# A change to a kernel

A Trainium2 kernel in raw Bass. Each change is traced through the code before it is run; then its result is given, and at the end why.

## The inputs

From the reference program:

~~~python
D_MODEL = 1024
BATCH = 1
SEQ = 2048
DEPTH = 2
DEC_BATCH = 8
DEC_SEQ = 4
PAST_LEN = 4096
PAGE_SIZE = 128
HEAD_DIM = 128
H_A = 4
H_B = 4
H_C = 4
H_D = 4
W_A = H_A * HEAD_DIM
W_B = H_B * HEAD_DIM
W_C = H_C * HEAD_DIM
W_D = H_D * HEAD_DIM
CONV_W = 4
CHUNK = 64
Q_BLOCK = 128
D_BRANCHES = ((128, 1), (512, 4), (2048, 16))
D_WIN_MAX = 2048
RET_DECAY_EXP0 = 5.0
ALIBI_MAX_BIAS = 8.0
FORGET_BIAS_INIT = 3.0
EPS = 1e-6
N_EVEN = (DEPTH + 1) // 2
N_ODD = DEPTH // 2
EVEN_SPLITS = (W_A, W_A, W_A, W_A, H_A, H_A, W_B, W_B, W_B, W_B)
ODD_SPLITS = (W_C, W_C, W_C, W_C, H_C, W_D, W_D, W_D, W_D)
EVEN_IN = 4 * W_A + 2 * H_A + 4 * W_B
ODD_IN = 4 * W_C + H_C + 4 * W_D
kernel_name = 'hybrid_deltanet_retention_fox_dilated_step'
F32 = jnp.float32
~~~

The reference program's inputs, by name, type and shape:

~~~text
x_prompt: float32 [1, 2048, 1024]
x_sample: float32 [8, 4, 1024]
cache_fox_k: float32 [320, 1, 128, 4, 128]
cache_fox_v: float32 [320, 1, 128, 4, 128]
cache_fox_logf: float32 [320, 1, 128, 4]
page_table: int32 [8, 32]
cache_win_k: float32 [1, 8, 2048, 4, 128]
cache_win_v: float32 [1, 8, 2048, 4, 128]
state_delta: float32 [1, 8, 4, 128, 128]
state_delta_conv: float32 [1, 8, 3, 1536]
state_ret: float32 [1, 8, 4, 128, 128]
norm_even: float32 [1, 1024]
w_in_even: float32 [1, 1024, 4104]
conv_w: float32 [1, 4, 1536]
a_log: float32 [1, 4]
dt_bias: float32 [1, 4]
a_norm: float32 [1, 128]
b_norm: float32 [1, 512]
w_out_even: float32 [1, 1024, 1024]
norm_odd: float32 [1, 1024]
w_in_odd: float32 [1, 1024, 4100]
c_q_norm: float32 [1, 128]
c_k_norm: float32 [1, 128]
f_bias: float32 [1, 4]
d_q_norm: float32 [1, 128]
d_k_norm: float32 [1, 128]
w_out_odd: float32 [1, 1024, 1024]
~~~

## The kernel

This version passes the check below. Parts that the changes do not touch are left out, as marked.

~~~python
from contextlib import ExitStack
import numpy as np
import concourse.bass as bass
from concourse import mybir
from concourse.alu_op_type import AluOpType as ALU
F32 = mybir.dt.float32
I32 = mybir.dt.int32
ACT = mybir.ActivationFunctionType
X = mybir.AxisListType.X
P = 128
D_MODEL = 1024
KT = D_MODEL // P
T = 2048
TILES = T // P
B = 8
L = 4
TS = B * L
NT = T + TS
CH = 416
NC = NT // CH
H = 4
HD = H * P
G = 4
PAGE = 128
NPG = 32
NPHYS = 320
WBUF = 2048
WT = 7
# ... lines 29 to 34 left out
def shape_constants():
# ... lines 36 to 68 left out
    rows = window_rows().reshape(WT, P)
# ... lines 70 to 74 left out
    names, cols, at = {}, [], 0
# ... lines 76 to 80 left out
    pack = np.concatenate(cols, 1)
# ... lines 82 to 109 left out
def clear(nc, sems):
    with nc.Block() as block:
        @block.gpsimd
        def _(pool):
            for s in sems[0::5]:
                pool.sem_clear(s)
        @block.vector
        def _(dve):
            for s in sems[1::5]:
                dve.sem_clear(s)
        @block.scalar
        def _(act):
            for s in sems[2::5]:
                act.sem_clear(s)
        @block.sync
        def _(sp):
            for s in sems[3::5]:
                sp.sem_clear(s)
        @block.tensor
        def _(pe):
            for s in sems[4::5]:
                pe.sem_clear(s)
class Chip:
    pass
def load_tokens(nc, k, io):
    with ExitStack() as c:
        sem = lambda n: c.enter_context(nc.semaphore(n))
# ... lines 137 to 203 left out
def token_norms(nc, k, io):
    with ExitStack() as c:
        sem = lambda n: c.enter_context(nc.semaphore(n))
        squared, added, summed, logged, rooted = sem("squared"), sem("added"), sem("summed"), sem("logged_x"), sem("rooted")
        w_loaded, w_scaled = sem("w_loaded_first"), sem("w_scaled_first")
# ... lines 209 to 246 left out
def row_gates_even(nc, k, io):
    with ExitStack() as c:
        sem = lambda n: c.enter_context(nc.semaphore(n))
        w_loaded, w_zero, w_scaled = sem("gw_loaded"), sem("gw_zero"), sem("gw_scaled")
# ... lines 251 to 254 left out
        rows = c.enter_context(nc.sbuf_tensor("rows", [36, NT], F32))
# ... lines 256 to 340 left out
def project_head(nc, k, io, c, branch, h, dst):
    sem = lambda n: c.enter_context(nc.semaphore(f"{n}_{branch}"))
    w_loaded, w_scaled, proj_ready, proj_taken = sem("w_loaded"), sem("w_scaled"), sem("proj_ready"), sem("proj_taken")
# ... lines 344 to 372 left out
        last = pe.matmul(k.ps[SUMS + n][:, 0:CH], k.c("ones"), src[:, n * CH:(n + 1) * CH], start=True, stop=True)
# ... lines 374 to 380 left out
        self.eng, self.sem, self.n = eng, sem, 0
# ... lines 382 to 385 left out
def head_A(nc, k, io, h):
    with ExitStack() as c:
        sbuf = lambda n, s: c.enter_context(nc.sbuf_tensor(n, s, F32))[:]
        sem = lambda n: c.enter_context(nc.semaphore(n))
        raw = sbuf("raw", [P, 3, 3 + T + B * 7])
        g_row, g_exp, g_tile = sbuf("g_row", [P, NT]), sbuf("g_exp", [P, G * P]), sbuf("g_tile", [P, TILES + B])
        grp, more, kept = k.w, sbuf("grp", [P, 8, G * P]), k.qd[:, 0:4 * G * P].rearrange("p (m n) -> p m n", m=4)
# ... lines 393 to 400 left out
        S = sbuf("S", [P, 2, P])
# ... lines 402 to 594 left out
        def _(dve):
# ... lines 596 to 666 left out
            for gi, (t0, ng, w) in enumerate(groups):
# ... lines 668 to 674 left out
                row = g_row[0:w, t0:t0 + ng * w].rearrange("p (g n) -> p g n", g=ng)
# ... lines 676 to 694 left out
                def others():
                    kt = lambda ap: v3(ap, P)
# ... lines 697 to 725 left out
                take([cp(NTr, SUM), lambda h2, half: dve.tensor_tensor(part(X0, half), made(SUM, h2, half), hmask("ident", half), ALU.add)])
# ... lines 727 to 867 left out
def head_B(nc, k, io, h):
    with ExitStack() as c:
        sbuf = lambda n, s: c.enter_context(nc.sbuf_tensor(n, s, F32))[:]
        sem = lambda n: c.enter_context(nc.semaphore(n))
# ... lines 872 to 1071 left out
def output_projection(nc, k, io, layer):
    with ExitStack() as c:
        sem = lambda n: c.enter_context(nc.semaphore(f"{n}_{layer}"))
        wout = c.enter_context(nc.sbuf_tensor(f"wout{layer}", [P, KT, D_MODEL], F32))[:]
        o = k.big[:, 0:2 * KT * CH].rearrange("p (s k n) -> p s k n", s=2, k=KT)
        wo_loaded, o_loaded = [sem(f"wo_loaded{m}") for m in range(KT)], [sem("o_loaded0"), sem("o_loaded1")]
        w_loaded, w_scaled = sem("w_loaded_next"), sem("w_scaled_next")
        load_weights, scale_weights = head_weights(k, io, "C", 0, w_loaded, w_scaled)
        y_made, y_added = sem("y_made"), sem("y_added")
# ... lines 1081 to 1086 left out
        def _(sp):
            for m in range(KT):
                sp.dma_start(wout[:, :, m * P:(m + 1) * P], w.rearrange("(k p) n -> p k n", p=P)[:, :, m * P:(m + 1) * P]).then_inc(wo_loaded[m], 16)
# ... lines 1090 to 1096 left out
        def _(pe):
# ... lines 1098 to 1102 left out
            for n in range(NC):
                pe.wait_ge(o_loaded[n % 2], 16 * (n // 2 + 1))
                for m in range(KT):
                    at = n * KT + m
                    if n == 0:
                        pe.wait_ge(wo_loaded[m], 16)
# ... lines 1109 to 1113 left out
                    last.then_inc(y_made, 1)
# ... lines 1115 to 1119 left out
        def _(dve):
            def add_square(at):
# ... lines 1122 to 1125 left out
                else:
                    dve.wait_ge(sq_added, at)
                    dve.tensor_tensor(total[:, n, :], total[:, n, :], sq[:, at % 2, :], ALU.add).then_inc(sq_added, 1)
            for n in range(NC):
                for m in range(KT):
                    at = n * KT + m
                    dve.wait_ge(y_made, at + 1)
                    x = k.xT[:, m, n * CH:(n + 1) * CH]
                    dve.tensor_tensor(x, x, k.ps[at % 4][:, 0:CH], ALU.add).then_inc(y_added, 1)
# ... lines 1135 to 1139 left out
        def _(act):
# ... lines 1141 to 1143 left out
            for n in range(2):
                act.dma_start(o[:, n], io.scr_o[:, :, n * CH:(n + 1) * CH].rearrange("k p n -> p k n")).then_inc(o_loaded[n], 16)
            for n in range(NC):
# ... lines 1147 to 1155 left out
                if n + 2 < NC:
                    act.wait_ge(y_made, (n + 1) * KT)
                    act.dma_start(o[:, n % 2], io.scr_o[:, :, (n + 2) * CH:(n + 3) * CH].rearrange("k p n -> p k n")).then_inc(o_loaded[n % 2], 16)
# ... lines 1159 to 1163 left out
def row_gates_odd(nc, k, io):
    with ExitStack() as c:
        sem = lambda n: c.enter_context(nc.semaphore(n))
        w_loaded, w_scaled = sem("fw_loaded"), sem("fw_scaled")
        row_ready, row_taken = sem("f_row_ready"), sem("f_row_taken")
        a_step, d_step = sem("f_act"), sem("f_dve")
        turned, cols_ready, stored = sem("f_turned"), sem("f_cols"), sem("f_stored")
        w = c.enter_context(nc.sbuf_tensor("fw", [P, KT, 4], F32))
        rows = c.enter_context(nc.sbuf_tensor("frows", [4, NT], F32))
# ... lines 1173 to 1176 left out
        def _(sp):
            sp.dma_start(w[:, :, :], io.w_in_odd[0].rearrange("(k p) c -> p k c", p=P)[:, :, 2048:2052]).then_inc(w_loaded, 16)
# ... lines 1179 to 1185 left out
        def _(dve):
            dve.memset(one[:, :], 1.0)
            dve.wait_ge(w_loaded, 16)
# ... lines 1189 to 1194 left out
            dve.tensor_scalar(rows[:, :], rows[:, :], k.small[0:4, 2:3], 0.0, ALU.add, ALU.min).then_inc(d_step, 1)
            dve.wait_ge(d_step, 1)
            dve.tensor_tensor(rows[:, :], rows[:, :], tmp[:, :], ALU.subtract).then_inc(d_step, 1)
            dve.wait_ge(d_step, 2)
            dve.tensor_tensor_scan(tmp[:, 0:T], one[:, :], rows[:, 0:T], 0.0, ALU.mult, ALU.add).then_inc(d_step, 1)
# ... lines 1200 to 1204 left out
        def _(act):
            act.wait_ge(row_taken, NC)
            act.activation(tmp[:, :], rows[:, :], ACT.Abs, bias=k.small[0:4, 2:3]).then_inc(a_step, 1)
# ... lines 1208 to 1228 left out
def head_attention(nc, k, io, h, branch):
    with ExitStack() as c:
        sbuf = lambda n, s: c.enter_context(nc.sbuf_tensor(f"{n}{branch}", s, F32))[:]
        sem = lambda n: c.enter_context(nc.semaphore(f"{n}_{branch}"))
# ... lines 1233 to 1235 left out
        sc = sbuf("sc", [P, 2, T])
# ... lines 1237 to 1245 left out
        keep = k.foxs if fox else k.wins
# ... lines 1247 to 1252 left out
        s = {n: sem(n) for n in names}
# ... lines 1254 to 1264 left out
        def _(sp):
# ... lines 1266 to 1276 left out
            else:
                for dst, ap in ((io.out_win_k_sample, ktok), (io.out_win_v_sample, vtok)):
                    for b in range(B):
                        sp.dma_start(dst[0, b, WBUF - L:WBUF, bass.ds(h, 1), :].rearrange("l o d -> l (o d)"), ap[b * L:(b + 1) * L, TILES, :]).then_inc(s["stored"], 16)
# ... lines 1281 to 1289 left out
        def _(pe):
# ... lines 1291 to 1345 left out
            def turn_output(i):
# ... lines 1347 to 1349 left out
                pe.transpose(k.ps[6 + i % 2][:, P:2 * P], otok[:, i % 2, :], k.c("ident")).then_inc(s["o_turned"], 1)
# ... lines 1351 to 1366 left out
        def _(dve):
# ... lines 1368 to 1390 left out
            def soften(i, ch):
# ... lines 1392 to 1396 left out
                dve.tensor_tensor_reduce(slots[i % 3][:, j * P:j * P + n], k.ps[ch][:, 0:n], bias[:, at:at + n], 1.0, -3e38,
                                         ALU.add, ALU.max, cmax[:, i % 3, ch:ch + 1]).then_inc(s["scores_kept"], 1)
# ... lines 1399 to 1428 left out
        def _(act):
# ... lines 1430 to 1444 left out
            for i in range(TILES):
                if i + 1 < TILES:
                    soft(i + 1)
                for ch in range(2, n_chunks[i]):
                    at = first[i] + ch
                    n = in_chunk(i, ch) * P
                    act.wait_ge(s["wt_made"], at + 1)
                    act.copy(wt[:, at % 2, 0:n], k.ps[4 + at % 2][:, 0:n]).then_inc(s["wt_kept_s"], 1)
    clear(nc, w_sems + list(s.values()))
# ... lines 1454 to 1461 stand in the diff
PV_ITEMS = ITEMS + 2
PV_FIRST = 4
TURN_FIRST = 32
# ... lines 1465 to 1471 stand in the diff
    with ExitStack() as c:
        sbuf = lambda n, s: c.enter_context(nc.sbuf_tensor(n, s, F32))[:]
# ... lines 1474 to 1506 stand in the diff
        s = {n: sem(n) for n in names}
        block = c.enter_context(nc.Block())
        kf, vf = io.cache_fox_k.rearrange("n o t h d -> n t (o h d)"), io.cache_fox_v.rearrange("n o t h d -> n t (o h d)")
# ... lines 1510 to 1516 stand in the diff
                return src[b, 512 * i:512 * (i + 1), :].rearrange("(g r) c -> g r c", r=16)[:, 0:4, :]
            return src[b, 1536 + P * (i - 3):1536 + P * (i - 2), :]
        def page_value(q):
            return q if q < NPG else q - 1
        @block.sync
        def _(sp):
            for it in range(B * ITEMS):
                b, p = divmod(it, ITEMS)
                if p < NPG:
                    page = page_of(k, sp, b, p)
                if it >= RING:
                    sp.wait_ge(s["k_turned"], it - RING + 1)
                src = kf[bass.ds(page, 1)].rearrange("o t c -> (o t) c") if p < NPG else window_tile(kw, b, p - NPG)
                sp.dma_start(kring[:, it % RING, :], src).then_inc(k_loaded[it % RING], 16)
        @block.gpsimd
        def _(pool):
            for blk in range(2):
                pool.indirect_dma_start(lf_pages[:, blk, :], None, io.cache_fox_logf.rearrange("n o t h -> n (o t h)"),
                                        bass.IndirectOffsetOnAxis(ap=k.pages_col[:, blk:blk + 1], axis=0)).then_inc(s["lf_loaded"], 16)
            def load_weights(half):
                for i in range(4):
                    m = 4 * half + i
                    if half:
# ... lines 1540 to 1549 stand in the diff
            pool.dma_start(scr_x, x_tokens).then_inc(s["x_stored"], 16)
# ... lines 1551 to 1565 stand in the diff
                    for t in range(4 * (b - 5), 4 * (b - 4)):
                        pool.wait_ge(s["y_taken"], 2 * (t + 1))
                        pool.dma_start(io.out_y_prompt[0, t * P:(t + 1) * P, :], yrow[:, t % 2, :]).then_inc(y_stored[t % 2], 16)
# ... lines 1569 to 1575 stand in the diff
        @block.tensor
        def _(pe):
            def prepare():
                pe.matmul(k.ps[6][0:TS, 0:H], k.c("s_prefix")[0:TS, :], k.logf_cols[0:TS, TILES, :], start=True, stop=True).then_inc(s["prefix"], 1)
                for f, keep in enumerate((k.foxs, k.wins)):
                    for hh in range(H):
                        last = pe.matmul(k.ps[2 + f][0:TS, hh * TS:(hh + 1) * TS], keep[:, 1, hh, :], keep[:, 0, hh, :], start=True, stop=True)
                    last.then_inc(s["dot"], 1)
                for half in range(2):
                    for j in range(4):
                        last = pe.transpose(k.ps[half][0:TS, j * P:(j + 1) * P], k.xT[:, 4 * half + j, T:NT], k.c("ident"))
                    last.then_inc(s["x_turned"], 1)
                pe.wait_ge(s["lf_loaded"], 32)
                for blk in range(2):
# ... lines 1590 to 1626 stand in the diff
                pe.transpose(k.ps[6][0:GR, 256:384], mx[:, f, :], k.c("ident")).then_inc(s["max_turned"], 1)
            def spread_maxima(b, f):
                pe.wait_ge(s["max_diag"], 2 * b + f + 1)
                pe.matmul(k.ps[6][:, 384:384 + GR], k.c("ones")[0:GR, :], mdiag[:, f, :], start=True, stop=True).then_inc(s["max_made"], 1)
            def weigh(b, q):
# ... lines 1632 to 1639 stand in the diff
                else:
                    at = ITEMS * b + page_value(q)
# ... lines 1642 to 1648 stand in the diff
                pe.wait_ge(s["sums_ready"], 2 * b + f + 1)
                if 2 * b + f:
# ... lines 1651 to 1668 stand in the diff
                t, half = divmod(i, 2)
                pe.wait_ge(s["y_added"], min(4 * (6 + t // 4), 4 * BLOCKS))
                if i:
                    pe.wait_ge(s["y_taken"], i)
                for j in range(4):
                    last = pe.transpose(k.ps[7][:, j * P:(j + 1) * P], k.xT[:, 4 * half + j, t * P:(t + 1) * P], k.c("ident"))
# ... lines 1675 to 1705 stand in the diff
                            weigh(b - 1, q)
                if b < BLOCKS and p < 32:
                    project(b, p)
                if b >= 5 and p >= TURN_FIRST:
                    turn_tokens(8 * (b - 5) + p - TURN_FIRST)
                    if p == ITEMS - 1:
                        turn_tokens(8 * (b - 5) + 7)
            output(B - 1, 1)
            pe.wait_ge(s["res_done"], 2 * B)
            pe.wait_ge(s["left_loaded"], 64)
            for j in range(KT):
                for strip in range(4):
# ... lines 1718 to 1730 stand in the diff
            def new_scores():
                dve.memset(sc, -BIG)
                dve.wait_ge(s["prefix"], 1)
                dve.tensor_scalar(col, k.ps[6][0:TS, 0:H], -1.0, None, ALU.mult).then_inc(s["negated"], 1)
                dve.wait_ge(s["dot"], 2)
                dve.wait_ge(s["negated"], 1)
                dve.tensor_tensor(k.snew[:, 0], k.ps[2][0:TS, 0:P].rearrange("p (h t) -> p h t", h=H), repeat(col, 2, TS), ALU.add).then_inc(s["centred"], 1)
                dve.tensor_tensor(k.snew[:, 1], k.ps[3][0:TS, 0:P].rearrange("p (h t) -> p h t", h=H),
                                  k.c("s_window")[0:TS, :].rearrange("p (h t) -> p h t", h=H), ALU.add)
                dve.wait_ge(s["centred"], 1)
                d.after(dve.tensor_tensor(k.snew[:, 0], k.snew[:, 0], repeat(k.c("s_bias")[0:TS, :], 1, H), ALU.add))
                dve.engine_nop().then_inc(s["snew_ready"], 1)
            def forget_sums(blk):
                dve.wait_ge(s["lf_turned"], blk + 1)
                d.after(dve.tensor_copy(lft[:, blk, :], k.ps[4 + blk]))
                for hh in range(H):
                    at = slice(hh * P, (hh + 1) * P)
                    last = dve.tensor_tensor_scan(pre[:, blk, at], k.c("page_reset"), lft[:, blk, at], 0.0, ALU.mult, ALU.add)
# ... lines 1749 to 1770 stand in the diff
            def spread(b, f):
                dve.wait_ge(s["max_turned"], 2 * b + f + 1)
                d.after(dve.tensor_reduce(mrow[:, f:f + 1], k.ps[6][0:GR, 256:384], X, ALU.max))
                dve.tensor_scalar(mdiag[:, f, :], k.c("ident")[0:GR, 0:GR], mrow[:, f:f + 1], None, ALU.mult).then_inc(s["max_diag"], 1)
            def shift(b, f):
                dve.wait_ge(s["max_made"], 2 * b + f + 1)
                n = parts[f].stop - parts[f].start
                dve.tensor_tensor(pr[:, b % 2, parts[f], :], sc[:, parts[f], :], repeat(k.ps[6][:, 384:384 + GR], 1, n), ALU.subtract).then_inc(s["shifted"], 1)
            def sums(b, f):
                dve.wait_ge(s["exp_done"], 2 * b + f + 1)
# ... lines 1781 to 1794 stand in the diff
            def add(b, unit):
                dve.wait_ge(s["y_made"], 4 * b + unit + 1)
                x = k.xT[:, 4 * (b // 4) + unit, (b % 4) * SPAN:(b % 4 + 1) * SPAN]
                dve.tensor_tensor(x, x, k.ps[7], ALU.add).then_inc(s["y_added"], 1)
            new_scores()
            for blk in range(2):
# ... lines 1801 to 1863 stand in the diff
                act.wait_ge(s["shifted"], 2 * b + f + 1)
                act.activation(pr[:, b % 2, parts[f], :], pr[:, b % 2, parts[f], :], ACT.Exp).then_inc(s["exp_done"], 1)
            def take_tokens(i):
                t, half = divmod(i, 2)
                act.wait_ge(s["y_turned"], i + 1)
                if t >= 2:
                    act.wait_ge(y_stored[t % 2], 16 * (t // 2))
                act.copy(yrow[:, t % 2, half * 512:(half + 1) * 512], k.ps[7]).then_inc(s["y_taken"], 1)
            for half in range(2):
# ... lines 1873 to 1891 stand in the diff
                if b >= 5 and p >= TURN_FIRST:
# ... lines 1893 to 1899 stand in the diff
        k = Chip()
        width = io.c_pack.shape[1]
        k.xT, k.rstd = sb("xT", [P, KT, NT]), sb("rstd", [P, NT])
        k.pack = sb("pack", [P, width])
        k.c = lambda n: k.pack[:, const_names[n][0]:const_names[n][0] + const_names[n][1]]
        k.big = sb("big", [P, 4 * NT + KT * 4 * P + NT])
        k.qkvz = k.big[:, 0:4 * NT].rearrange("p (m n) -> p m n", m=4)
        k.w = k.big[:, 4 * NT:4 * NT + KT * 4 * P].rearrange("p (k n) -> p k n", k=KT)
        k.qd = k.big[:, 4 * NT + KT * 4 * P:]
# ... lines 1909 to 1911 left out
        k.vec, k.small, k.pages = sb("vec", [P, 5]), sb("small", [36, 4]), sb("pages", [1, B * NPG], I32)
        k.pages_col = sb("pages_col", [P, 2], I32)
        k.eps, k.one, k.zero = sb("eps", [P, 1]), sb("one", [P, 1]), sb("zero", [P, 324])
        k.ps4 = c.enter_context(nc.psum_tensor("ps0123", [P, 4 * 512], F32))[:]
        k.ps = [k.ps4[:, i * 512:(i + 1) * 512] for i in range(4)]
        k.ps += [c.enter_context(nc.psum_tensor(f"ps{i}", [P, 512], F32))[:] for i in range(4, 8)]
        with nc.semaphore("windows_shifted") as windows_shifted:
# ... lines 1919 to 1939 left out
                k.foxs, k.wins = sb("foxs", [P, 3, H, TS]), sb("wins", [P, 3, H, TS])
# ... lines 1941 to 2009 left out
        self.scr_o = t["scr_o"]
# ... lines 2011 to 2019 left out
def declare(nc, inputs):
# ... lines 2021 to 2024 left out
    for n, a in given.items():
        arrays[f"in_{n}"] = a
        tensors[n] = nc.dram_tensor(f"in_{n}", a.shape, mybir.dt.from_np(a.dtype), kind="ExternalInput").ap()
    for n, shape in _OUTS:
        tensors[f"out_{n}"] = nc.dram_tensor(f"out_{n}", shape, F32, kind="ExternalOutput").ap()
    tensors["scr_g"] = nc.dram_tensor("scr_g", (H, NT), F32).ap()
    tensors["scr_f"] = nc.dram_tensor("scr_f", (H, T), F32).ap()
    tensors["scr_o"] = nc.dram_tensor("scr_o", (2 * H, P, NT), F32).ap()
# ... lines 2033 to 2037 left out
    io, arrays, names = declare(nc, inputs)
# ... lines 2039 to 2041 left out
~~~

## The check

Each version is built for the chip and then run in the instruction-level simulator with its race detector on. The run must end, and the outputs must be finite and agree with the reference within bounds. A version can fail by a data race, a semaphore race, a deadlock, NaN or inf, wrong values, a read of memory that it has not written, or a refusal by the build. The simulator fills memory that was never written with NaN and refuses most reads of bytes that still belong to an earlier tile.

## Change 1, to the kernel above

~~~diff
--- before.py
+++ after.py
@@ -1454,8 +1454,9 @@
 RING = 4
 VRING = 8
 ITEMS = NPG + WT
-GROUPS = -(-ITEMS // G)
-FOX_GROUPS = NPG // G
+PAGES = 8
+GROUPS = -(-ITEMS // PAGES)
+FOX_GROUPS = NPG // PAGES
 GR = H * L
 SPAN = 512
 BLOCKS = 2 * T // SPAN
@@ -1465,7 +1466,7 @@
 def page_of(k, eng, b, p):
     return eng.value_load(k.pages[0:1, b * NPG + p:b * NPG + p + 1], min_val=0, max_val=NPHYS - 1)
 def in_group(g):
-    return min(G, ITEMS - G * g)
+    return min(PAGES, ITEMS - PAGES * g)
 def value_step(q):
     return PV_FIRST + q * (ITEMS - PV_FIRST) // PV_ITEMS
 def finish(nc, k, io, scr_x):
@@ -1474,33 +1475,32 @@
         sem = lambda n: c.enter_context(nc.semaphore(n))
         big = k.big
         wout = big[:, 0:4096].rearrange("p (i k n) -> p i k n", i=4, k=KT)
-        kt = big[:, 4096:8192].rearrange("p (s h t) -> p s h t", s=2, h=H)
-        o_first = big[:, 8192:12288]
-        srow = big[:, 12288:12800]
-        pr = big[:, 12800:12800 + 2 * 656].rearrange("p (s n g) -> p s n g", s=2, g=GR)
-        strips = big[:, 14112:14368]
+        kt = big[:, 4096:12288].rearrange("p (s n c) -> p s n c", s=2, n=PAGES)
+        pr = big[:, 12288:13600].rearrange("p (s n g) -> p s n g", s=2, g=GR)
+        strips = big[:, 13600:13856]
+        ov = big[:, 13856:14112].rearrange("p (f n) -> p f n", f=2)
         kring = k.rstd[:, 0:RING * HD].rearrange("p (r c) -> p r c", r=RING)
-        o_second = sbuf("o_second", [P, 4096])
-        o = [x.rearrange("p (k n) -> p k n", k=KT) for x in (o_first, o_second)]
-        wout_left = o_first.rearrange("p (i k n) -> p i k n", i=4, k=KT)
+        o_words = sbuf("o_words", [P, 4096])
+        o = o_words.rearrange("p (k n) -> p k n", k=KT)
+        wout_left = o_words.rearrange("p (i k n) -> p i k n", i=4, k=KT)
         vring = sbuf("vring", [P, VRING, HD])
         yrow = sbuf("yrow", [P, 2, D_MODEL])
-        ystrip = sbuf("ystrip", [P, 256])
-        sc = sbuf("sc_all", [P, NPG + 1 + WT + 1, GR])
-        lf_pages, fbias = sbuf("lf_pages", [P, 2, PAGE * H]), sbuf("fbias", [P, 2, HD])
+        sc = k.pack[:, 256:256 + 41 * GR].rearrange("p (n g) -> p n g", g=GR)
+        lf_pages, fbias = vring[:, 0:2, :], sbuf("fbias", [P, 2, HD])
+        srow, qrep = sbuf("srow", [P, PAGES, 4, 32]), sbuf("qrep", [P, 2, 4, H, TS])
         lft, pre, later = [yrow.rearrange("p a n -> p (a n)")[:, 0:1024].rearrange("p (a n) -> p a n", a=2),
                            yrow.rearrange("p a n -> p (a n)")[:, 1024:2048].rearrange("p (a n) -> p a n", a=2),
-                           o_second[:, 0:1024].rearrange("p (a n) -> p a n", a=2)]
-        x_tokens = o_second[0:TS, 1024:2048]
+                           vring[:, 2:4, :]]
+        x_tokens = vring[0:TS, 4:6, :].rearrange("p a n -> p (a n)")
         col = sbuf("newcol", [TS, H])
         mx, sm, rs, res = [sbuf(n, [P, 2, GR]) for n in ("mx", "sm", "rs", "res")]
-        mrow, mdiag, ov = sbuf("mrow", [GR, 2]), sbuf("mdiag", [GR, 2, GR]), sbuf("ov", [P, 2, P])
+        mrow, mdiag = sbuf("mrow", [GR, 2]), sbuf("mdiag", [GR, 2, GR])
         k_loaded = [sem(f"k_loaded{i}") for i in range(RING)]
         v_loaded = [sem(f"v_loaded{i}") for i in range(VRING)]
-        w_loaded, o_loaded, y_stored = [sem(f"wo_loaded{i}") for i in range(4)], [sem(f"op_loaded{i}") for i in range(2)], [sem(f"y_stored{i}") for i in range(2)]
+        w_loaded, y_stored = [sem(f"wo_loaded{i}") for i in range(4)], [sem(f"y_stored{i}") for i in range(2)]
         names = ["lf_loaded", "lf_turned", "later_ready", "fbias_made", "fbias_kept", "prefix", "dot", "negated", "centred", "snew_ready",
                  "x_turned", "x_kept", "x_stored", "strips_loaded", "left_loaded",
-                 "k_turned", "kt_kept_v", "kt_kept_s", "rows_made", "rows_kept", "scores_turned", "scores_taken",
+                 "o_loaded", "queries_copied", "k_turned", "rows_made", "rows_kept", "scores_turned", "scores_taken",
                  "max_cols", "max_turned", "max_diag", "max_made", "shifted", "exp_done", "sums_ready", "sums_made",
                  "v_used", "pv_made", "ov_ready", "ot_made", "res_done", "y_made", "y_added", "y_turned", "y_taken",
                  "sample_made", "sample_added", "sample_stored", "order"]
@@ -1510,7 +1510,6 @@
         kw, vw = (a[0].rearrange("b r h d -> b r (h d)") for a in (io.cache_win_k, io.cache_win_v))
         w_rows = io.w_out_odd[0].rearrange("(k p) n -> p k n", p=P)
         parts = (slice(0, NPG + 1), slice(NPG + 1, NPG + 2 + WT))
-        wait_copy = lambda eng, it: eng.wait_ge(s["kt_kept_s" if it % 2 else "kt_kept_v"], it // 2 + 1)
         slots = [(b, p) for b in range(B + 1) for p in range(ITEMS)]
         def window_tile(src, b, i):
             if i < 3:
@@ -1540,10 +1539,10 @@
                         pool.wait_ge(s["y_made"], 12 + i + 1)
                     pool.dma_start(wout[:, i], w_rows[:, :, m * P:(m + 1) * P]).then_inc(w_loaded[i], 16)
             def load_heads(blk):
-                if blk >= 2:
-                    pool.wait_ge(s["y_made"], 4 * (blk - 1))
+                if blk:
+                    pool.wait_ge(s["y_made"], 4 * blk)
                 n = blk % 4
-                pool.dma_start(o[blk % 2], io.scr_o[:, :, n * SPAN:(n + 1) * SPAN].rearrange("k p n -> p k n")).then_inc(o_loaded[blk % 2], 16)
+                pool.dma_start(o, io.scr_o[:, :, n * SPAN:(n + 1) * SPAN].rearrange("k p n -> p k n")).then_inc(s["o_loaded"], 16)
             load_weights(0)
             load_heads(0)
             pool.wait_ge(s["x_kept"], 1)
@@ -1551,15 +1550,13 @@
             pool.wait_ge(s["x_stored"], 16)
             for j in range(4):
                 pool.dma_start(strips[32 * j:32 * j + 32, :], scr_x[:, 256 * j:256 * j + 256]).then_inc(s["strips_loaded"], 16)
-            pool.wait_ge(s["fbias_made"], 2)
-            load_heads(1)
             for b in range(B + 1):
                 if b == 3:
                     load_weights(1)
-                if b + 2 < BLOCKS:
-                    load_heads(b + 2)
-                if b == 6:
-                    pool.wait_ge(s["y_made"], 4 * 7)
+                if b + 1 < BLOCKS:
+                    load_heads(b + 1)
+                if b == BLOCKS - 1:
+                    pool.wait_ge(s["y_made"], 4 * BLOCKS)
                     for i in range(4):
                         pool.dma_start(wout_left[:, i], w_rows[:, :, i * P:(i + 1) * P]).then_inc(s["left_loaded"], 16)
                 if b >= 5:
@@ -1569,7 +1566,7 @@
             pool.wait_ge(s["sample_added"], 1)
             y = io.out_y_sample.rearrange("b l d -> (b l) d")
             for j in range(4):
-                pool.dma_start(y[:, 256 * j:256 * j + 256], ystrip[32 * j:32 * j + 32, :]).then_inc(s["sample_stored"], 16)
+                pool.dma_start(y[:, 256 * j:256 * j + 256], strips[32 * j:32 * j + 32, :]).then_inc(s["sample_stored"], 16)
             pool.wait_ge(s["sample_stored"], 64)
             for i in range(2):
                 pool.wait_ge(y_stored[i], 16 * (TILES // 2))
@@ -1590,37 +1587,37 @@
                     for hh in range(H):
                         last = pe.transpose(k.ps[4 + blk][:, hh * P:(hh + 1) * P], lf_pages[:, blk, :].rearrange("p (t h) -> p h t", h=H)[:, hh, :], k.c("ident"))
                     last.then_inc(s["lf_turned"], 1)
-                pe.wait_ge(s["x_kept"], 1)
-                pe.wait_ge(s["snew_ready"], 1)
             def forget_bias():
                 for blk in range(2):
                     pe.wait_ge(s["later_ready"], blk + 1)
                     pe.matmul(k.ps[4 + blk], k.c("later"), lft[:, blk, :], start=True, stop=False)
                     pe.matmul(k.ps[4 + blk], k.c("ones"), later[:, blk, :], start=False, stop=True).then_inc(s["fbias_made"], 1)
-            def turn_keys(it):
-                pe.wait_ge(k_loaded[it % RING], 16 * (it // RING + 1))
-                if it >= 2:
-                    wait_copy(pe, it - 2)
-                for hh in range(H):
-                    last = pe.transpose(k.ps[it % 2][:, hh * P:(hh + 1) * P], kring[:, it % RING, hh * P:(hh + 1) * P], k.c("ident"))
-                last.then_inc(s["k_turned"], 1)
             def score(b, g):
                 at, n = GROUPS * b + g, in_group(g)
-                for p in range(max(0, n - 2), n):
-                    wait_copy(pe, ITEMS * b + G * g + p)
+                pe.wait_ge(s["k_turned"], ITEMS * b + PAGES * g + n)
                 if at:
                     pe.wait_ge(s["rows_kept"], at)
-                keep = k.wins if g >= FOX_GROUPS else k.foxs
-                for hh in range(H):
-                    last = pe.matmul(k.ps[2][32 * hh:32 * hh + 32, 0:n * P], keep[:, 0, hh, :], kt[:, at % 2, hh, 0:n * P], start=True, stop=True)
+                else:
+                    pe.wait_ge(s["x_kept"], 1)
+                    pe.wait_ge(s["snew_ready"], 1)
+                    pe.wait_ge(s["queries_copied"], 1)
+                f = int(g >= FOX_GROUPS)
+                for j in range(4):
+                    for row in range(4):
+                        lane = slice(32 * row, 32 * row + 32)
+                        for hh in range(H):
+                            last = pe.matmul(k.ps[row][32 * hh:32 * hh + 32, 0:n * 32], qrep[lane, f, j, hh, :],
+                                             kt[lane, at % 2, 0:n, (4 * hh + j) * 32:(4 * hh + j + 1) * 32], start=(j == 0), stop=(j == 3))
                 last.then_inc(s["rows_made"], 1)
-            def turn_scores(b, g):
+            def turn_scores(b, g, half):
                 at, n = GROUPS * b + g, in_group(g)
                 pe.wait_ge(s["rows_kept"], at + 1)
-                if at:
-                    pe.wait_ge(s["scores_taken"], at)
-                for i in range(n):
-                    last = pe.transpose(k.ps[3][:, i * P:(i + 1) * P], srow[:, i * P:(i + 1) * P], k.c("ident"))
+                if at or half:
+                    pe.wait_ge(s["scores_taken"], 2 * at + half)
+                else:
+                    pe.wait_ge(s["fbias_kept"], 1)
+                for i in range(4 * half, min(4 * half + 4, n)):
+                    last = pe.transpose(k.ps[5][:, (i % 4) * P:(i % 4 + 1) * P], srow[:, i, :, :].rearrange("p a r -> p (a r)"), k.c("ident"))
                 last.then_inc(s["scores_turned"], 1)
             def turn_maxima(b, f):
                 pe.wait_ge(s["max_cols"], 2 * b + f + 1)
@@ -1632,8 +1629,8 @@
                 f = int(q > NPG)
                 if q in (0, NPG + 1):
                     pe.wait_ge(s["exp_done"], 2 * b + f + 1)
-                    if b:
-                        pe.wait_ge(s["res_done"], 2 * (b - 1) + f + 1)
+                    if 2 * b + f:
+                        pe.wait_ge(s["ov_ready"], 2 * b + f)
                 first, final = q in (0, NPG + 1), q in (NPG, PV_ITEMS - 1)
                 if final:
                     rows, weights = (k.winv if f else k.foxv).rearrange("t h d -> t (h d)"), pr[0:TS, b % 2, q, :]
@@ -1642,7 +1639,7 @@
                     pe.wait_ge(v_loaded[at % VRING], 16 * (at // VRING + 1))
                     rows, weights = vring[:, at % VRING, :], pr[:, b % 2, q, :]
                 for hh in range(H):
-                    last = pe.matmul(k.ps[4 + f][32 * hh:32 * hh + L, 0:P], weights[:, L * hh:L * hh + L], rows[:, hh * P:(hh + 1) * P],
+                    last = pe.matmul(k.ps[4][32 * hh:32 * hh + L, 0:P], weights[:, L * hh:L * hh + L], rows[:, hh * P:(hh + 1) * P],
                                      start=first, stop=final)
                 last.then_inc(s["pv_made" if final else "v_used"], 1)
             def output(b, f):
@@ -1651,18 +1648,18 @@
                     pe.wait_ge(s["res_done"], 2 * b + f)
                 pe.matmul(k.ps[6][:, 400 + GR * f:400 + GR * (f + 1)], k.c("ones"), sm[:, f, :], start=True, stop=True).then_inc(s["sums_made"], 1)
                 pe.wait_ge(s["ov_ready"], 2 * b + f + 1)
-                pe.transpose(k.ps[4 + f][:, P:2 * P], ov[:, f, :], k.c("ident")).then_inc(s["ot_made"], 1)
+                pe.transpose(k.ps[6][:, 0:P], ov[:, f, :], k.c("ident")).then_inc(s["ot_made"], 1)
             def project(b, p):
                 unit, j = divmod(p, KT)
                 if p == 0:
-                    pe.wait_ge(o_loaded[b % 2], 16 * (b // 2 + 1))
+                    pe.wait_ge(s["o_loaded"], 16 * (b + 1))
                     if b >= 6:
                         pe.wait_ge(s["y_taken"], 8 * (b - 5))
                 if j == 0:
                     pe.wait_ge(w_loaded[unit], 16 * (b // 4 + 1))
                     if 4 * b + unit:
                         pe.wait_ge(s["y_added"], 4 * b + unit)
-                last = pe.matmul(k.ps[7], wout[:, unit, j, :], o[b % 2][:, j, :], start=(j == 0), stop=(j == KT - 1))
+                last = pe.matmul(k.ps[7], wout[:, unit, j, :], o[:, j, :], start=(j == 0), stop=(j == KT - 1))
                 if j == KT - 1:
                     last.then_inc(s["y_made"], 1)
             def turn_tokens(i):
@@ -1675,31 +1672,27 @@
                 last.then_inc(s["y_turned"], 1)
             prepare()
             for b, p in slots:
-                if b < B:
-                    turn_keys(ITEMS * b + p)
-                if b == 0 and p == 12:
+                if b == 0 and p == 4:
                     forget_bias()
                 if b and p == 0:
+                    spread_maxima(b - 1, 0)
                     score(b - 1, GROUPS - 1)
-                if b and p == 1:
-                    turn_scores(b - 1, GROUPS - 1)
-                    if b > 1:
-                        output(b - 2, 1)
-                if b < B and p % G == 1 and p > G:
-                    score(b, p // G - 1)
-                if b < B and p % G == 3 and p > G:
-                    turn_scores(b, p // G - 1)
-                if b and p == 3:
+                if b > 1 and p == 1:
+                    output(b - 2, 1)
+                if b and p in (2, 3):
+                    turn_scores(b - 1, GROUPS - 1, p - 2)
+                if b and p == 5:
                     turn_maxima(b - 1, 1)
-                if b and p == 5:
+                if b and p == 7:
                     spread_maxima(b - 1, 1)
-                if b and p == 33:
+                if b < B and p % PAGES == 1 and p > PAGES:
+                    score(b, p // PAGES - 1)
+                if b < B and p % PAGES in (3, 4) and p > PAGES:
+                    turn_scores(b, p // PAGES - 1, p % PAGES - 3)
+                if b and p == 34:
                     output(b - 1, 0)
-                if b < B and p == ITEMS - 2:
+                if b < B and p == ITEMS - 1:
                     turn_maxima(b, 0)
-                if b < B and p == ITEMS - 1:
-                    turn_scores(b, GROUPS - 2)
-                    spread_maxima(b, 0)
                 if b:
                     for q in range(PV_ITEMS):
                         if value_step(q) == p:
@@ -1718,13 +1711,6 @@
                     w = (wout_left if strip < 2 else wout)[:, 2 * (strip % 2):2 * (strip % 2) + 2, j, :]
                     last = pe.matmul(k.ps[2][32 * strip:32 * strip + 32, 0:256], k.osample[:, j, :], w, start=(j == 0), stop=(j == KT - 1))
             last.then_inc(s["sample_made"], 1)
-        def take_keys(eng, copy, it, kept):
-            b, p = divmod(it, ITEMS)
-            at, i = GROUPS * b + p // G, p % G
-            eng.wait_ge(s["k_turned"], it + 1)
-            if at >= 2 and i < 2:
-                eng.wait_ge(s["rows_made"], at - 1)
-            copy(kt[:, at % 2, :, i * P:(i + 1) * P], k.ps[it % 2].rearrange("p (h t) -> p h t", h=H)).then_inc(s[kept], 1)
         @block.vector
         def _(dve):
             d = Order(dve, s["order"])
@@ -1749,22 +1735,29 @@
                 d.after(last)
                 p3 = pre[:, blk, :].rearrange("p (x n) -> p x n", n=NPG)
                 dve.tensor_tensor(later[:, blk, :].rearrange("p (x n) -> p x n", n=NPG), repeat(p3[:, :, NPG - 1], 2, NPG), p3, ALU.subtract).then_inc(s["later_ready"], 1)
-            def take_columns(b, g):
-                at, n = GROUPS * b + g, in_group(g)
-                to = G * g + int(g >= FOX_GROUPS)
-                dve.wait_ge(s["scores_turned"], at + 1)
+            def turn_keys(it):
+                dve.wait_ge(k_loaded[it % RING], 16 * (it // RING + 1))
+                b, p = divmod(it, ITEMS)
+                at = GROUPS * b + p // PAGES
+                if at >= 2 and p % PAGES == 0:
+                    dve.wait_ge(s["rows_made"], at - 1)
+                dve.transpose(kt[:, at % 2, p % PAGES, :], kring[:, it % RING, :]).then_inc(s["k_turned"], 1)
+            def take_columns(b, g, half):
+                at, n = GROUPS * b + g, min(4, in_group(g) - 4 * half)
+                to = PAGES * g + 4 * half + int(g >= FOX_GROUPS)
+                dve.wait_ge(s["scores_turned"], 2 * at + half + 1)
                 dve.tensor_copy(sc[:, to:to + n, :].rearrange("p n (h q) -> p n h q", h=H),
-                                k.ps[3][:, 0:n * P].rearrange("p (n h c) -> p n h c", n=n, h=H)[:, :, :, b * L:(b + 1) * L]).then_inc(s["scores_taken"], 1)
+                                k.ps[5][:, 0:n * P].rearrange("p (n h c) -> p n h c", n=n, h=H)[:, :, :, b * L:(b + 1) * L]).then_inc(s["scores_taken"], 1)
             def maxima(b, f):
                 if f == 0:
                     dve.tensor_copy(sc[0:TS, NPG, :].rearrange("p (h q) -> p h q", h=H), k.snew[:, 0, :, b * L:(b + 1) * L])
-                    dve.wait_ge(s["scores_taken"], GROUPS * b + FOX_GROUPS)
+                    dve.wait_ge(s["scores_taken"], 2 * (GROUPS * b + FOX_GROUPS))
                     at = sc[:, 0:NPG, :].rearrange("p n (h q) -> p n h q", h=H)
                     bias = fbias[:, b // 4, :].rearrange("p (h b n) -> p b n h", h=H, b=4)[:, b % 4]
                     d.after(dve.tensor_tensor(at, at, repeat(bias, 3, L), ALU.add))
                 else:
                     dve.tensor_copy(sc[0:TS, NPG + 1 + WT, :].rearrange("p (h q) -> p h q", h=H), k.snew[:, 1, :, b * L:(b + 1) * L])
-                    dve.wait_ge(s["scores_taken"], GROUPS * (b + 1))
+                    dve.wait_ge(s["scores_taken"], 2 * GROUPS * (b + 1))
                     at = sc[:, NPG + 1:NPG + 1 + WT, :]
                     d.after(dve.tensor_tensor(at, at, k.c("window_past").rearrange("p (n g) -> p n g", n=WT), ALU.add))
                 dve.tensor_reduce(mx[:, f, :], sc[:, parts[f], :].rearrange("p n g -> p g n"), X, ALU.max).then_inc(s["max_cols"], 1)
@@ -1781,14 +1774,14 @@
                 dve.tensor_reduce(sm[:, f, :], pr[:, b % 2, parts[f], :].rearrange("p n g -> p g n"), X, ALU.add).then_inc(s["sums_ready"], 1)
             def keep_output(b, f):
                 dve.wait_ge(s["pv_made"], 2 * b + f + 1)
-                dve.tensor_copy(ov[:, f, :], k.ps[4 + f][:, 0:P]).then_inc(s["ov_ready"], 1)
+                dve.tensor_copy(ov[:, f, :], k.ps[4][:, 0:P]).then_inc(s["ov_ready"], 1)
             def result(b, f):
                 keep = (k.foxs, k.wins)[f]
                 dve.wait_ge(s["sums_made"], 2 * b + f + 1)
+                dve.wait_ge(s["ot_made"], 2 * b + f + 1)
                 d.after(dve.reciprocal(rs[:, f, :], k.ps[6][:, 400 + GR * f:400 + GR * (f + 1)]))
-                dve.wait_ge(s["ot_made"], 2 * b + f + 1)
                 d.after(dve.tensor_tensor(res[:, f, :].rearrange("p (h q) -> p h q", h=H),
-                                          k.ps[4 + f][:, P:2 * P].rearrange("p (h c) -> p h c", h=H)[:, :, 0:L],
+                                          k.ps[6][:, 0:P].rearrange("p (h c) -> p h c", h=H)[:, :, 0:L],
                                           rs[:, f, :].rearrange("p (h q) -> p h q", h=H), ALU.mult))
                 dve.tensor_tensor(k.osample[:, f * H:(f + 1) * H, b * L:(b + 1) * L], res[:, f, :].rearrange("p (h q) -> p h q", h=H),
                                   keep[:, 2, :, b * L:(b + 1) * L], ALU.mult).then_inc(s["res_done"], 1)
@@ -1801,63 +1794,66 @@
                 forget_sums(blk)
             for b, p in slots:
                 it = ITEMS * b + p
-                if b < B and it % 2 == 0:
-                    take_keys(dve, dve.tensor_copy, it, "kt_kept_v")
-                if b == 0 and p == 13:
+                if b < B:
+                    turn_keys(it)
+                if b == 0 and p == 4:
                     for blk in range(2):
                         dve.wait_ge(s["fbias_made"], blk + 1)
                         last = dve.tensor_copy(fbias[:, blk, :], k.ps[4 + blk])
                     last.then_inc(s["fbias_kept"], 1)
                 if b and p == 0:
-                    take_columns(b - 1, GROUPS - 2)
+                    shift(b - 1, 0)
                     if b > 1:
                         keep_output(b - 2, 1)
-                if b and p == 2:
-                    if b > 1:
-                        result(b - 2, 1)
-                    take_columns(b - 1, GROUPS - 1)
+                if b > 1 and p == 2:
+                    result(b - 2, 1)
+                if b and p in (3, 4):
+                    take_columns(b - 1, GROUPS - 1, p - 3)
+                if b and p == 4:
                     maxima(b - 1, 1)
-                if b and p == 4:
+                if b and p == 6:
                     spread(b - 1, 1)
-                if b and p == 6:
+                if b and p == 8:
                     shift(b - 1, 1)
-                if b and p == 8:
+                if b and p == 10:
                     sums(b - 1, 0)
-                if b and p == 10:
+                if b and p == 12:
                     sums(b - 1, 1)
-                if b < B and p % G == 0 and p >= 2 * G:
-                    take_columns(b, p // G - 2)
-                if b and p == 32:
+                if b < B and p % PAGES in (4, 5) and p > PAGES:
+                    take_columns(b, p // PAGES - 1, p % PAGES - 4)
+                if b and p == 33:
                     keep_output(b - 1, 0)
-                if b and p == 34:
+                if b and p == 35:
                     result(b - 1, 0)
-                if b < B and p == ITEMS - 3:
+                if b < B and p == ITEMS - 2:
                     maxima(b, 0)
-                if b < B and p == ITEMS - 2:
+                if b < B and p == ITEMS - 1:
                     spread(b, 0)
-                if b < B and p == ITEMS - 1:
-                    shift(b, 0)
                 if b < BLOCKS and p < 32 and p % KT == KT - 1:
                     add(b, p // KT)
             keep_output(B - 1, 1)
             result(B - 1, 1)
             dve.wait_ge(s["strips_loaded"], 64)
             dve.wait_ge(s["sample_made"], 1)
-            dve.tensor_tensor(ystrip, strips, k.ps[2][:, 0:256], ALU.add).then_inc(s["sample_added"], 1)
+            dve.tensor_tensor(strips, strips, k.ps[2][:, 0:256], ALU.add).then_inc(s["sample_added"], 1)
         @block.scalar
         def _(act):
             def take_scores(b, g):
-                at, n = GROUPS * b + g, in_group(g) * P
+                at, n = GROUPS * b + g, in_group(g)
                 act.wait_ge(s["rows_made"], at + 1)
                 if at:
-                    act.wait_ge(s["scores_turned"], at)
-                act.copy(srow[:, 0:n], k.ps[2][:, 0:n]).then_inc(s["rows_kept"], 1)
+                    act.wait_ge(s["scores_turned"], 2 * at)
+                act.copy(srow[:, 0:n].rearrange("p n a r -> p a n r"),
+                         k.ps4.rearrange("p (a n) -> p a n", a=4)[:, :, 0:n * 32].rearrange("p a (n r) -> p a n r", r=32)).then_inc(s["rows_kept"], 1)
             def values(at):
                 b, i = divmod(at, ITEMS)
                 if i < NPG:
                     page = page_of(k, act, b, i)
                 if at >= VRING:
                     act.wait_ge(s["v_used"], at - VRING + 1)
+                elif at == 0:
+                    act.wait_ge(s["fbias_made"], 2)
+                    act.wait_ge(s["x_stored"], 16)
                 src = vf[bass.ds(page, 1)].rearrange("o t c -> (o t) c") if i < NPG else window_tile(vw, b, i - NPG)
                 act.dma_start(vring[:, at % VRING, :], src).then_inc(v_loaded[at % VRING], 16)
             def exponent(b, f):
@@ -1873,19 +1869,23 @@
                 act.wait_ge(s["x_turned"], half + 1)
                 last = act.copy(x_tokens[:, half * 512:(half + 1) * 512], k.ps[half][0:TS, :])
             last.then_inc(s["x_kept"], 1)
+            for f, keep in enumerate((k.foxs, k.wins)):
+                for j in range(4):
+                    for row in range(4):
+                        last = act.copy(qrep[32 * row:32 * row + 32, f, j], keep[32 * j:32 * j + 32, 0])
+            last.then_inc(s["queries_copied"], 1)
             used_at = [(b + 1, value_step(q)) for b in range(B) for q in range(PV_ITEMS) if q not in (NPG, PV_ITEMS - 1)]
             asked = 0
             for b, p in slots:
                 it = ITEMS * b + p
-                if b < B and it % 2:
-                    take_keys(act, act.copy, it, "kt_kept_s")
                 if b and p == 0:
+                    take_scores(b - 1, GROUPS - 1)
+                if b and p == 1:
                     exponent(b - 1, 0)
-                    take_scores(b - 1, GROUPS - 1)
-                if b and p == 7:
+                if b and p == 9:
                     exponent(b - 1, 1)
-                if b < B and p % G == 1 and p > G:
-                    take_scores(b, p // G - 1)
+                if b < B and p % PAGES == 1 and p > PAGES:
+                    take_scores(b, p // PAGES - 1)
                 while asked < B * ITEMS and ((asked < VRING and it >= 2 * asked + 16) or (asked >= VRING and used_at[asked - VRING] < (b, p))):
                     values(asked)
                     asked += 1
@@ -1893,7 +1893,7 @@
                     take_tokens(8 * (b - 5) + p - TURN_FIRST)
                     if p == ITEMS - 1:
                         take_tokens(8 * (b - 5) + 7)
-    clear(nc, k_loaded + v_loaded + w_loaded + o_loaded + y_stored + list(s.values()))
+    clear(nc, k_loaded + v_loaded + w_loaded + y_stored + list(s.values()))
 def build(nc, io, const_names, stop=99):
     with ExitStack() as c:
         sb = lambda n, s, dt=F32: c.enter_context(nc.sbuf_tensor(n, s, dt))[:]
~~~

### Trace

1. Hunks in diff order.
 - Constants: `PAGES = 8` replaces `G` here, so GROUPS = ceil(39/8) = 5 and FOX_GROUPS = 4; `in_group` gives 8,8,8,8,7.
 - Buffers: `kt`, `pr`, `strips`, `ov` re-laid in `big`; one `o_words` for two `o` buffers; `sc` in `k.pack`; `lf_pages`, `later`, `x_tokens` in `vring`; new `srow`, `qrep`.
 - Semaphores: `o_loaded` and `queries_copied` are added; `kt_kept_*` and `op_loaded*` are removed.
 - Pool: `load_heads` single-buffered; the sample result leaves from `strips`.
 - PE: key transposes removed; `score` uses banks 0-3, `turn_scores` bank 5 in halves, values bank 4, the output transpose bank 6.
 - DVE: `turn_keys` transposes, `take_columns` reads halves, schedule shifted.
 - ACT: four-bank `take_scores`, the `qrep` copies, a guard in `values`.

2. Layout of `big`: 5·2080 + 4096 = 14496 columns. wout 0:4096; kt 4096:12288 (2·8·512 = 8192); pr 12288:13600 (2·41·16 = 1312); strips to 13856; ov to 14112. Nothing overlaps. The named SBUF tensors shrink: `ystrip` 256, `sc_all` 656, `lf_pages` 1024 and `ov` 256 go, while `srow` and `qrep` bring 2048.

3. `sc = k.pack[:, 256:912]` overwrites constants. Are any of them read later (`s_window`, `s_bias`, `later`, `page_reset`, `window_past`)? The order of the columns is built in omitted lines, so this stays undecided and carries no verdict.

4. Arithmetic of the new score. A DVE transpose works on 32×32 blocks, as the Trainium skill's VectorE page states. So `kt[32row+d, page, 32c+t]` holds key token 32row+t, feature 32c+d. With c = 4hh+j, the `lane` rows contract feature chunk j of head hh, and `qrep[lane, f, j, hh]` is `keep[32j:32j+32, 0, hh]`, the same chunk. j = 0..3 accumulates with `start=(j == 0)`. Each (row, hh) group sits in bank `row`, quadrant hh, so no `start` clears another open group, and different row tiles write different banks. Output is 32×(n·32), at most 256 columns. A 3-D moving operand against a 2-D output already stands in the final sample matmul. `srow[p, page, a, r]` then gives token 32a+r. Values are right.

5. `kt` reuse: `if at >= 2 and p % PAGES == 0: dve.wait_ge(s["rows_made"], at - 1)`. For at = 2 (slot 0,16), group 0 is scored at PE slot 9. For b = 1, p = 8, at = 6 needs group 4 of b = 0, scored at PE (1,0). No cycle. `kring`: SP waits `k_turned` ≥ it−3, incremented by its only reader.

6. Banks 0-3: at = 0 waits `x_kept`, `snew_ready`, `queries_copied`; later `rows_kept` ≥ at. Bank 5: the first trip waits `fbias_kept`, after which half h waits `scores_taken` ≥ 2at+h; DVE increments once per half, so before at = 4, half 1 the count needed is 9, namely eight from groups 0-3 and one from half 0. That closes.

7. Bank 4 is now shared by f = 0 and f = 1. `weigh(b-1, 33)` falls in slot 4 + 33·35//41 = 32 and waits `ov_ready` ≥ 2(b−1)+1, from DVE slot 33. Does DVE reach 33 without PE going past 32? Slot 31 `add` needs project 31; slot 32 `turn_keys` needs group 2 (PE 25); `keep_output` needs q = 32, in slot 31. No deadlock.

8. vring aliases: `values(0)` waits `fbias_made` ≥ 2 (PE has read `lf_pages` and `later`) and `x_stored` ≥ 16; later values issue behind it on ACT. Closed by `elif at == 0`.

9. Pool: `load_heads(b+1)` waits `y_made` ≥ 4(b+1), so `o` is free. For b = 3, `load_weights(1)` waits 13..16 first. For b = 7, `wout_left` waits 32. `project(7, 0)` needs the load at pool b = 6, behind `y_taken` 8 from slots (5,32..38). No cycle.

10. Bank 6: 0:128 output transpose (new), 256:384 maxima, 384:400 spread maxima, 400:432 sums. The PSUM page says a PE write and a DVE read in one bank × quadrant collide even at disjoint columns. `result` now waits `ot_made` before `reciprocal`, so that read is ordered against the transpose. What of `shift`, which reads `k.ps[6][:, 384:384 + GR]`?

11. Trip b = 2. PE (2,0): `spread_maxima(1, 0)` increments `max_made` to 3, then `score(1, 4)`. DVE (2,0): `turn_keys(78)`, then `shift(1, 0)` waits `max_made` ≥ 3 and reads bank 6, then `keep_output(0, 1)`. PE (2,1): `output(0, 1)` waits `sums_ready` ≥ 2 and `res_done` ≥ 1, then its `pe.matmul(k.ps[6][:, 400 + GR * f:...` writes bank 6 on all partitions.

12. Does any PE wait between the spread matmul and this sums matmul cover the shift?
 - `k_turned` ≥ 78: DVE (1,38), before the shift.
 - `rows_kept` ≥ 9: group 3's copy on ACT.
 - `project(2, 0)` and the rest: `o_loaded` 48, `w_loaded`, `y_added` ≥ 8 (DVE (1,31)).
 - `sums_ready` ≥ 2: DVE (1,12). `res_done` ≥ 1: DVE (1,35).
 - `ov_ready` ≥ 2 does follow the shift on DVE, but stands after the sums matmul.
 None covers it. The old text ran `turn_scores(b - 1, GROUPS - 1)` before `output(b - 2, 1)` at p = 1, and its `scores_taken` ≥ at came from `take_columns` at DVE (b,0), after the shift. The move to p in (2,3) removed that wait. The same pair recurs for b = 2..8.

13. Other bank 6 pairs: `output(b-1, 0)` waits `sums_ready` from DVE slot 10, after the shift at 8; `turn_maxima(b-1, 1)` waits `max_cols` from slot 4, after `result` at 2; `turn_maxima(b, 0)` waits slot 37, after `result` at 35. All ordered.

14. Weighing. Columns 384:400 and 416:432 are disjoint, and 64 score matmuls lie between, so bytes never clash and actual overlap is unlikely; a detector that looks only at bytes or at elapsed time would let it pass. By bank and by order, the DVE read and the PE write are unordered. No deadlock, stale read or wrong value was found on the printed lines. The likeliest failure is a race report on bank 6 at b = 2.

Verdict before the run: it fails with a data race (chance of passing: 42 in 100).

### Result

The version failed with a data race.

~~~text
PsumBankConflict: PSUM bank conflict (core 0): PE WRITE(ps6) and the earlier DVE READ(ps6) both use PSUM bank 6, partitions 0-31, and nothing orders them: the earlier instruction is DVE instruction #3532 and engine PE is only synchronized with DVE instructions through #3530.
Prior Instruction I-17152 : DVE TensorTensor wait:S[max_made]>=3 out=[dt.float32@big_set+12944:[[14496, 128], [1, 528]]] in=[dt.float32@pack_set+256:[[2072, 128], [1, 528]], dt.float32@ps6_set+384:[[512, 128], [0, 33], [1, 16]]] op=AluOpType.subtract  update:S[shifted]++1
Current Instruction I-12465 :  PE Matmult wait:S[res_done]>=1 out=[dt.float32@ps6_set+416:[[512, 128], [1, 16]]] in=[dt.float32@sm_set+16:[[32, 128], [1, 16]], dt.float32@pack_set+128:[[2072, 128], [1, 128]]] start_tensor_calc=True stop_tensor_calc=True tile_size=(128, 128) tile_position=(0, 0)  update:S[sums_made]++1
~~~

## Trying a fix

Steps 11 and 12 found this. DVE #3532 is `shift(1, 0)`, reading bank 6 from column 384 and waiting `max_made` >= 3; the PE write at column 416 is the sums matmul of `output(0, 1)`, whose `res_done` >= 1 leaves PE synchronized only through #3530.

~~~diff
--- before.py
+++ after.py
@@ -1679,4 +1679,5 @@
                     score(b - 1, GROUPS - 1)
                 if b > 1 and p == 1:
+                    pe.wait_ge(s["shifted"], 2 * b - 1)
                     output(b - 2, 1)
                 if b and p in (2, 3):
~~~

`shift(b - 1, 0)` brings `shifted` to 2(b - 1) + 1 = 2b - 1, so every sums matmul at slot (b, 1), b = 2..8, follows that read. It needs only `spread_maxima(b - 1, 0)`, already issued at (b, 0), so no cycle appears. The other bank 6 pairs are ordered. The main risk left is wrong values from the constants under `sc`, whose columns are built in omitted lines. Chance of passing: 80 in 100.

The patched version passed the check.

The patched version passed, so `shifted` ≥ 2b − 1 cures the fault, giving up overlap of the sums matmul with the shift; it was not run on a chip. "leaves PE synchronized only through #3530" is misattributed: of PE's waits up to that matmul, `max_diag` ≥ 3 reaches furthest along DVE, and `res_done` ≥ 1 reaches only DVE (1,35). "It needs only" omits `turn_keys(ITEMS * b)` ahead on DVE for b < B; its `rows_made` is met by PE (b−1,33). The value risk guessed at left-out lines.

## Why change 1 failed

The Trainium skill's PSUM page makes a TensorE write and a VectorE read collide by bank × quadrant, disjoint columns included. Before the change, `turn_scores(b - 1, GROUPS - 1)` preceded `output(b - 2, 1)`; its `scores_taken` wait was met in DVE (b,0), after the shift. The change moves it to slots 2 and 3, behind that `output`, and no earlier wait covers the shift. The hardware does not arbitrate: on a chip, overlap in time could raise the collision error and spoil the read (not run).

The trace in hindsight. The forecast of a data race was right. Steps 10 to 12 decided it: they named the pair, at b = 2, and weighed the waits between the spread and sums matmuls. Recounted, score (1,4) needs `k_turned` ≥ 39+32+7 = 78. The recurrence for b = 2..8 gives the patch the thresholds 3, 5, and so on to 15, for outputs 0 to 6.

Step 3 rested on left-out lines for the constants under `sc`. The patched version keeps that overlay and passes, so the check does not object to it. Step 14's "actual overlap is unlikely" is a guess about timing that no run shows.

To carry over. When a change moves or drops a step that carried a wait, list what that wait also ordered for the steps that used to follow it, in whatever bank they work. Check each pair of PSUM accesses by two engines by bank and quadrant, even where the columns are disjoint.
